# A change to a kernel

A Trainium2 kernel in raw Bass. Each change is traced through the code before it is run; then its result is given, and at the end why.

## The inputs

From the reference program:

~~~python
D_MODEL = 1024
BATCH = 1
SEQ = 1024
DEPTH = 2
N_EVEN = (DEPTH + 1) // 2
N_ODD = DEPTH // 2
MLA_HEADS = 8
MLA_NOPE = 64
MLA_ROPE = 32
MLA_V = 64
MLA_Q_RANK = 256
MLA_KV_RANK = 128
MLA_COLS = MLA_Q_RANK + MLA_KV_RANK + MLA_ROPE
MLA_SCALE = (MLA_NOPE + MLA_ROPE) ** -0.5
Q_BLOCK = 128
GDN_HEADS = 8
GDN_DK = 64
GDN_DV = 64
GDN_CONV = 4
GDN_CHUNK = 64
GDN_QKV = GDN_HEADS * (2 * GDN_DK + GDN_DV)
GDN_COLS = GDN_QKV + 2 * GDN_HEADS + GDN_HEADS * GDN_DV
HY_IN = MLA_COLS + GDN_COLS
HY_MIX = MLA_HEADS * MLA_V + GDN_HEADS * GDN_DV
RET_HEADS = 8
RET_DK = D_MODEL // RET_HEADS
RET_DV = 2 * D_MODEL // RET_HEADS
RET_CHUNK = 128
RET_IN = RET_HEADS * (2 * RET_DK + 2 * RET_DV)
RET_MIX = RET_HEADS * RET_DV
N_GROUPS = 4
EXPERTS_PER_GROUP = 8
N_EXPERTS = N_GROUPS * EXPERTS_PER_GROUP
TOP_K_IN_GROUP = 2
EXPERT_FF = 512
MOE_BLOCK = 128
ROPE_BASE = 10000.0
LN_EPS = 1e-5
RMS_EPS = 1e-6
DEEPNORM_ALPHA = (2.0 * DEPTH) ** 0.25
N_MOD = 6
~~~

The reference program's inputs, by name, type and shape:

~~~text
x: float32 [1, 1024, 1024]
c: float32 [1, 1024]
positions: int32 [1, 1024]
ada_w: float32 [2, 1024, 6144]
ada_b: float32 [2, 6144]
ln_mix_g: float32 [2, 1024]
ln_mix_b: float32 [2, 1024]
ln_ffn_g: float32 [2, 1024]
ln_ffn_b: float32 [2, 1024]
hy_w_in: float32 [1, 1024, 2480]
mla_q_norm: float32 [1, 256]
mla_w_uq: float32 [1, 256, 768]
mla_kv_norm: float32 [1, 128]
mla_w_ukv: float32 [1, 128, 1024]
gdn_conv_w: float32 [1, 4, 1536]
gdn_a_log: float32 [1, 8]
gdn_dt_bias: float32 [1, 8]
gdn_norm: float32 [1, 64]
hy_w_out: float32 [1, 1024, 1024]
ret_w_in: float32 [1, 1024, 6144]
ret_gn_g: float32 [1, 2048]
ret_gn_b: float32 [1, 2048]
ret_w_out: float32 [1, 2048, 1024]
moe_w_group: float32 [2, 1024, 4]
moe_b_group: float32 [2, 4]
moe_w_expert: float32 [2, 1024, 32]
moe_b_expert: float32 [2, 32]
moe_w_gate: float32 [2, 32, 1024, 512]
moe_w_up: float32 [2, 32, 1024, 512]
moe_w_down: float32 [2, 32, 512, 1024]
~~~

## The kernel

This version passes the check below. Parts that the changes do not touch are left out, as marked.

~~~python
import math
from contextlib import ExitStack
import numpy as np
import concourse.bass as bass
from concourse import mybir
from concourse.alu_op_type import AluOpType as ALU
P = 128
D = 1024
T = 1024
NT = T // P
KD = D // P
DEPTH = 2
NMOD = 6
# ... lines 14 to 17 left out
HEADS = 8
# ... lines 19 to 21 left out
MLA_SCALE = QD ** -0.5
# ... lines 23 to 27 left out
RDK, RDV = 128, 256
RET_MIX = HEADS * RDV
NG, EPG = 4, 8
NE = NG * EPG
# ... lines 32 to 35 left out
NFREQ = RDK // 2
NVEC = DEPTH * NMOD
FIRST = 2
# ... lines 39 to 43 left out
class Chain:
    def __init__(self, eng, sem, base=0):
        self.eng, self.sem, self.base, self.n = eng, sem, base, 0
# ... lines 47 to 52 left out
class Program:
    def __init__(self, nc, io):
        self.nc, self.io = nc, io
        self.keep = ExitStack()
        self.stages, self.left, self.cleared = 0, [], []
    def sb(self, ctx, name, shape, dt=F32):
        return ctx.enter_context(self.nc.sbuf_tensor(name, shape, dt))
    def ps(self, ctx, name, shape, dt=F32):
        return ctx.enter_context(self.nc.psum_tensor(name, shape, dt))
    def sems(self, ctx, tag, *names):
        while self.cleared and self.cleared[0][0] < self.stages:
            for h in self.cleared.pop(0)[1]:
                self.nc.release_semaphore(h)
        got = [self.nc.alloc_semaphore(f"{tag}_{n}") for n in names]
        ctx.callback(self.left.extend, got)
        return got
# ... lines 69 to 82 left out
def ada_panel(io, v, kk):
    layer, m = v // NMOD, v % NMOD
    return io["ada_w"][layer, kk * P:(kk + 1) * P, m * D:(m + 1) * D]
def constants(g, x):
    nc, io = g.nc, g.io
    k = g.keep
    g.ident = g.sb(k, "ident", [P, P])
    g.ones = g.sb(k, "ones", [P, P])
    g.upto = g.sb(k, "upto", [P, P])
    g.before = g.sb(k, "before", [P, P])
# ... lines 93 to 96 left out
    g.cols = g.sb(k, "cols", [P, P])
# ... lines 98 to 102 left out
    with ExitStack() as ctx:
        rows = g.sb(ctx, "rows", [P, P])
# ... lines 105 to 109 left out
        turn = g.sb(ctx, "turn", [P, NT, NFREQ])
# ... lines 111 to 119 left out
        w_in = g.sems(ctx, "c", *[f"w_in{i}" for i in range(FIRST * KD)])
# ... lines 121 to 228 left out
class Turn:
    def __init__(self, g, ctx, tag, layer, which):
        self.g = g
        self.pt = [g.ps(ctx, f"{tag}_pt{i}", [P, 512]) for i in range(2)]
        self.turned, self.act_out, self.dve_out = g.sems(ctx, tag, "turned", "act_out", "dve_out")
        self.shift, self.scale = g.mod[:, layer, 3 * which, :], g.mod[:, layer, 3 * which + 1, :]
# ... lines 235 to 242 left out
    def scalar(self, act, t, out):
        act.wait_ge(self.turned, 2 * t + 1)
        for kk in range(4):
            ins = act.activation(out[:, kk, :], self.pt[0][:, kk * P:(kk + 1) * P], ACT.Identity,
                                 bias=self.shift[:, kk:kk + 1], scale=self.scale[:, kk:kk + 1])
        ins.then_inc(self.act_out, 1)
    def vector(self, dve, t, out):
        dve.wait_ge(self.turned, 2 * t + 2)
        for kk in range(4, 8):
# ... lines 252 to 272 left out
def bc(ap, shape):
    return ap.to_broadcast(list(shape))
class GatedDelta:
    def __init__(self, g, ctx):
        sb = lambda name, shape: g.sb(ctx, "gd_" + name, shape)
        self.qkvT = sb("qkvT", [P, CT, T])
        self.beta = sb("beta", [P, NT, HEADS])
        self.gcol = sb("gcol", [P, NT, HEADS])
        self.ek = sb("ek", [P, NT, HEADS])
        self.egs = sb("egs", [P, NT, HEADS // 2])
        self.rows_dram = g.nc.dram_tensor("gd_rows", [NT * HEADS, P], F32).ap()
        self.inv_dram = [[g.nc.dram_tensor(f"gd_inv{k}{u}", [P, HEADS * 64], F32).ap() for u in range(2)] for k in range(2)]
        self.low_dram = [g.nc.dram_tensor(f"gd_low{u}", [64, 256], F32).ap() for u in range(2)]
def gdn_convolve(g, o, d):
    nc, io = g.nc, g.io
    w_dram = io["hy_w_in"][0].rearrange("(k p) n -> p k n", p=P)
    H = HEADS
    NQK = 2 * H * GD // P
    with ExitStack() as ctx:
# ... lines 292 to 294 left out
        rn = [g.sb(ctx, f"gc_rn{u}", [P, T]) for u in range(2)]
# ... lines 296 to 302 left out
        rows = g.sb(ctx, "gc_rows", [NT * H, P])
# ... lines 304 to 312 left out
        w_in = g.sems(ctx, "gc", "w_in0", "w_in1")
# ... lines 314 to 348 left out
        def _(pe):
            def sums(m):
# ... lines 351 to 468 left out
def hybrid_inputs(g, o):
    nc, io = g.nc, g.io
# ... lines 471 to 476 left out
    with ExitStack() as ctx:
# ... lines 478 to 483 left out
        sums = [latT[:, i, :] for i in range(2)]
# ... lines 485 to 499 left out
        b_in, = g.sems(ctx, "hi", "b_in")
# ... lines 501 to 619 left out
        def _(dve):
# ... lines 621 to 669 left out
            for t in range(NT):
                dve.wait_ge(qd, t + 1)
                for c0, heads in ((0, range(0, 5)), (512, range(5, 8))):
# ... lines 673 to 677 left out
                    last = Chain(dve, qrope, ch.n)
# ... lines 679 to 682 left out
def attention(g, o):
    nc, io = g.nc, g.io
    NB = T // P
# ... lines 686 to 689 left out
    with ExitStack() as ctx:
# ... lines 691 to 704 left out
        (w_in, krok, staged, kd, qd, kok, qok, scored, maxed, probs, turned, pTok, pv, topd, invd, normed, oTd, oTok) = g.sems(
            ctx, "at", "w_in", "krok", "staged", "kd", "qd", "kok", "qok", "scored", "maxed", "probs", "turned", "pTok",
            "pv", "topd", "invd", "normed", "oTd", "oTok")
# ... lines 708 to 781 left out
        def _(act):
            for u in range(2):
                act.copy(kT[u][NOPE:QD, :], o.krT[:, :]).then_inc(krok, 1)
            with act.Fori(0, PAIR) as m:
                for u in range(2):
                    act.wait_ge(kd, m * 2 + (u + 1))
                    act.copy(kT[u][0:NOPE, :], sc[0][0:NOPE, :]).then_inc(kok, 1)
                for n, (u, i) in enumerate(ITEMS):
                    act.wait_ge(maxed, m * NI + n + 1)
                    act.wait_ge(turned, m * NH + (upto_item[n - 2] if n >= 2 else 0))
                    act.activation(p[n % 2][:, 0:(i + 1) * P], sc[n % 2][:, 0:(i + 1) * P], ACT.Exp,
                                   bias=nmax[:, n:n + 1], scale=MLA_SCALE, accum_out=tot[:, n:n + 1]).then_inc(probs, 1)
                act.wait_ge(oTd, m + 1)
                act.copy(o.mixT[:, bass.ds(m, 1), :].rearrange("p a t -> p (a t)"), sc[0][:, :]).then_inc(oTok, 1)
        @block.vector
        def _(dve):
# ... lines 798 to 803 left out
            with dve.Fori(0, PAIR) as m:
# ... lines 805 to 809 left out
                for n, (u, i) in enumerate(ITEMS):
                    for b in range(i // 4 + 1):
                        h = HALVES.index((n, b))
                        nb = min(4, i + 1 - 4 * b)
                        dve.wait_ge(turned, m * NH + h + 1)
# ... lines 815 to 826 left out
def delta_rule(g, o, d):
    nc = g.nc
    H, C, B = HEADS, P, 16
    W = H * GD
    with ExitStack() as ctx:
        sb = lambda name, shape, dt=F32: g.sb(ctx, "dr_" + name, shape, dt)
# ... lines 833 to 850 left out
        bank = [g.ps(ctx, f"dr_b{i}", [P, 512]) for i in range(8)]
# ... lines 852 to 854 left out
        S = dict(zip(names, g.sems(ctx, "dr", *names)))
        grow_in, h_in, low_out, u_in, inv_out, inv_in = (
            g.sems(ctx, "dr", f"{n}0", f"{n}1") for n in ("grow_in", "h_in", "low_out", "u_in", "inv_out", "inv_in"))
# ... lines 858 to 870 left out
        def _(sp):
            def decays_in(c):
# ... lines 873 to 875 left out
                sp.dma_start(dec[b][:, :, :], grow[c].partition_broadcast(P)).then_inc(grow_in[b], 16)
            def heads_in(c):
# ... lines 878 to 880 left out
                for i in range(2):
                    sp.dma_start(eh[b][64 * i:64 * i + 64, :, :], growh[c, i].partition_broadcast(64)).then_inc(h_in[b], 16)
# ... lines 883 to 933 left out
        def _(pool):
# ... lines 935 to 967 left out
            def joins(c):
                pool.wait_ge(S["ltd"], 2 * c + 2)
                for k in range(2):
                    if c >= 2:
                        pool.wait_ge(S["pmm"], 3 * (c - 2) + k + 1)
                    for i in range(2):
# ... lines 974 to 976 left out
                        pool.tensor_tensor(LM[k][c % 2][q, :, :], LT[c % 3][q, :, q],
                                           bc(join[k][q, :].unsqueeze(1), [64, H, 64]), ALU.mult).then_inc(S["lms"], 1)
                pool.wait_ge(S["lms"], 4 * c + 4)
            def by_decay(c):
                pool.wait_ge(S["hexp"], c + 1)
                for dst, at, readers, done in ((kg, H // 2, "kgm", "kgd"), (qg, 0, "qgm", "qgd")):
                    if c >= 2:
                        pool.wait_ge(S[readers], c - 1)
                    pool.tensor_tensor(dst[c % 2][:, :, :], d.qkvT[:, at:at + H // 2, tok(c)], eh[c % 2][:, :, :], ALU.mult)\
                        .then_inc(S[done], 1)
            def gated(c):
# ... lines 988 to 1003 left out
        def _(pe):
# ... lines 1005 to 1012 left out
            def first_products(l, k):
# ... lines 1014 to 1019 left out
                quarters(bank[0], LM[k][l % 2], Td[l % 2]).then_inc(S["pmm"], 1)
            def second_products(l, k):
# ... lines 1022 to 1026 left out
                quarters(bank[0], Sd[l % 2], Pm).then_inc(S["tw"], 1)
                quarters(bank[2], Pm, Sd[l % 2]).then_inc(S["wt"], 1)
# ... lines 1029 to 1052 left out
            def tokens(b):
                wait("atd", 2 * b)
                for n, (at, done) in enumerate(((4, "turnk"), (8, "turnv"))):
                    for m in range(4):
                        mm = pe.transpose(bank[4 + n][:, m * C:(m + 1) * C], d.qkvT[:, at + m, tok(b)], g.ident[:, :])
                    mm.then_inc(S[done], 1)
# ... lines 1059 to 1074 left out
            def scores(b, src, done):
# ... lines 1076 to 1083 left out
                mm.then_inc(S[done], 1)
# ... lines 1085 to 1138 left out
        def _(act):
            wait = lambda name, n: act.wait_ge(S[name], n)
            def products(l, k):
                wait("pmm", 3 * l + k + 1)
                q = slice(64, 128) if k == 2 else slice(0, 128)
                act.copy(Pm[q, :, :].rearrange("p h c -> p (h c)"), bank[0][q, :]).then_inc(S["pmd"], 1)
            def values(b):
# ... lines 1146 to 1148 left out
                act.copy(f8(v[b % 3]), bank[5][:, :]).then_inc(S["vd"], 1)
            def output(r):
                wait("yT", r + 1)
                act.copy(o.mixT[:, 4:8, tok(r)], bank[6][:, :].rearrange("p (m c) -> p m c", c=C)).then_inc(S["mixd"], 1)
# ... lines 1153 to 1165 left out
            def corner(l):
# ... lines 1167 to 1169 left out
                act.mul(SF[l % 2][0:64, :, 64:128], w8(bank[2][0:64, :]), -1.0).then_inc(S["s12d"], 1)
# ... lines 1171 to 1199 left out
        def _(dve):
# ... lines 1201 to 1214 left out
            def updates(l, k):
                wait("tw", 2 * l + k + 1)
                dve.tensor_tensor(f8(Td[l % 2]), f8(Td[l % 2]), bank[0][:, :], ALU.subtract).then_inc(S["tsub"], 1)
                wait("wt", 2 * l + k + 1)
                if k == 0:
                    dve.tensor_tensor(f8(Sd[l % 2]), f8(Sd[l % 2]), bank[2][:, :], ALU.subtract).then_inc(S["ssub"], 1)
# ... lines 1221 to 1227 left out
            def new_values(r):
                wait("txm", r + 1)
                wait("kvm", r)
                dve.tensor_tensor(vn[:, :, :], w8(bank[7][:, :]), col(d.beta[:, r, :], P), ALU.mult).then_inc(S["vnd"], 1)
# ... lines 1232 to 1264 left out
            def output_norm(r):
                wait("orsd", r + 1)
                for i in range(2):
                    dve.tensor_tensor(y[r % 2][:, i::2, :], w8(bank[1 + 2 * i][:, 0:W // 2]),
                                      bc(ors[:, i::2].unsqueeze(2), [P, H // 2, GD]), ALU.mult).then_inc(S["yd"], 1)
# ... lines 1270 to 1301 left out
class Hybrid:
    def __init__(self, g, ctx):
        self.mixT = g.sb(ctx, "mixT0", [P, KD, T])
        self.ab = g.sb(ctx, "gdn_ab", [P, NT, 2 * HEADS])
        self.gate = g.sb(ctx, "gdn_gate", [P, NT, HEADS * GD])
# ... lines 1307 to 1311 left out
class ResidualNorm:
    def __init__(self, g, ctx, tag, x_dram, out_dram, layer, gate, gain, bias, NX, NZ, turn):
        self.NX, self.NZ, self.turn = NX, NZ, turn
        self.g, self.x_dram, self.out_dram = g, x_dram, out_dram
        self.gain_row, self.bias_row = gain, bias
        self.gate = g.mod[:, layer, gate, :]
        sb = lambda name, shape: g.sb(ctx, f"{tag}_{name}", shape)
        self.gate_b = sb("gate_b", [P, D])
        self.gain_b = sb("gain_b", [P, D])
        self.bias_b = sb("bias_b", [P, D])
        self.diag = sb("diag", [P, KD, P])
        self.x = [sb(f"x{i}", [P, D]) for i in range(self.NX)]
        self.z = [sb(f"z{i}", [P, D]) for i in range(self.NZ)]
        self.stats = sb("stats", [P, NT, 2, 6])
        self.mv = sb("mv", [P, NT, 2])
        self.rstd = sb("rstd", [P, NT])
        self.nmr = sb("nmr", [P, NT])
        names = "rows diagd gated gatec zmul zsum stat moments rooted rstdd nmrd normed gained done".split()
        self.S = dict(zip(names, g.sems(ctx, tag, *names)))
        self.x_in = g.sems(ctx, tag, *[f"x_in{i}" for i in range(self.NX)])
        self.stored = g.sems(ctx, tag, *[f"stored{i}" for i in range(self.NZ)])
    def load_rows(self, sp):
        sp.dma_start(self.gain_b[:, :], self.gain_row.partition_broadcast(P)).then_inc(self.S["rows"], 16)
        sp.dma_start(self.bias_b[:, :], self.bias_row.partition_broadcast(P)).then_inc(self.S["rows"], 16)
# ... lines 1336 to 1340 left out
    def store(self, sp, t):
        sp.wait_ge(self.S["done"], t + 1)
# ... lines 1343 to 1354 left out
    def gate_diag(self, dve):
        for kk in range(KD):
            dve.tensor_scalar(self.diag[:, kk, :], self.g.ident[:, :], self.gate[:, kk:kk + 1], None, ALU.mult)\
                .then_inc(self.S["diagd"], 1)
    def gate_rows(self, pe, banks):
        pe.wait_ge(self.S["diagd"], KD)
        for half in range(2):
            mm = pe.matmul(banks[:, half * 512:(half + 1) * 512], self.g.ones[:, :],
                           self.diag[:, 4 * half:4 * half + 4, :], start=True, stop=True)
        mm.then_inc(self.S["gated"], 1)
    def gate_copy(self, act, banks):
        act.wait_ge(self.S["gated"], 1)
        act.copy(self.gate_b[:, :], banks[:, :]).then_inc(self.S["gatec"], 1)
    def vector(self, dve, ready, y):
        for t in range(NT):
# ... lines 1370 to 1373 left out
            if t:
                self.turn.vector(dve, t - 1, self.g.columns(t - 1))
        self.turn.vector(dve, NT - 1, self.g.columns(NT - 1))
    def sum_and_moments(self, dve, t, y):
        S, z = self.S, self.z[t % self.NZ]
        if t == 0:
            dve.wait_ge(S["gatec"], 1)
        if t >= self.NZ:
            dve.wait_ge(self.stored[t % self.NZ], 16 * (t // self.NZ))
            dve.wait_ge(self.turn.turned, 2 * (t - self.NZ + 1))
        dve.tensor_tensor(z[:, :], y, self.gate_b[:, :], ALU.mult).then_inc(S["zmul"], 1)
        dve.wait_ge(S["zmul"], t + 1)
# ... lines 1386 to 1396 left out
        S, r = self.S, self.rstd[:, t:t + 1]
        dve.wait_ge(S["rooted"], t + 1)
        dve.reciprocal(r, r).then_inc(S["rstdd"], 1)
        dve.wait_ge(S["rstdd"], t + 1)
        dve.scalar_tensor_tensor(out=self.nmr[:, t:t + 1], in0=self.mv[:, t, 0:1], scalar=-1.0, in1=r,
                                 op0=ALU.mult, op1=ALU.mult).then_inc(S["nmrd"], 1)
    def apply_gain(self, dve, t):
        S, z = self.S, self.z[t % self.NZ]
        if t == 0:
# ... lines 1406 to 1412 stand in the diff
            act.wait_ge(S["moments"], 2 * t + 2)
            act.activation(self.rstd[:, t:t + 1], self.rstd[:, t:t + 1], ACT.Sqrt).then_inc(S["rooted"], 1)
            act.wait_ge(S["nmrd"], t + 1)
            act.activation(z[:, :], z[:, :], ACT.Identity, bias=self.nmr[:, t:t + 1],
# ... lines 1417 to 1422 stand in the diff
        self.turn.tensor(pe, t, self.z[t % self.NZ])
    def pool(self, pool, t):
        S, z = self.S, self.z[t % self.NZ]
        if t == 0:
# ... lines 1427 to 1433 stand in the diff
        rn = ResidualNorm(g, ctx, tag, x_dram, out_dram, layer, 2, io["ln_mix_g"][layer], io["ln_mix_b"][layer],
# ... lines 1435 to 1440 stand in the diff
        wr = w.rearrange("(k p) n -> p k n", p=P)
        @block.sync
# ... lines 1443 to 1448 stand in the diff
            rn.gate_rows(pe, py[2])
            for t in range(NT):
                if t == 2:
                    pe.wait_ge(rn.S["gatec"], 1)
                if t >= 3:
                    pe.wait_ge(rn.S["zmul"], t - 2)
                for kk in range(nk):
                    for half in range(2):
                        if t == 0 and half == 0 and kk % 4 == 0:
                            pe.wait_ge(w_in[kk // 4], 16)
                        mm = pe.matmul(py[t % 3][:, half * 512:(half + 1) * 512], mixT[:, kk, t * P:(t + 1) * P],
                                       ws[:, kk, half * 512:(half + 1) * 512], start=(kk == 0), stop=(kk == nk - 1))
# ... lines 1461 to 1475 stand in the diff
                rn.pool(pool, t)
class RetentionWeights:
    def __init__(self, g, ctx):
        self.w = [ctx.enter_context(g.nc.sbuf_tensor(f"ret_w{u}", [P, KD, 2 * RDK + 2 * RDV], F32, side="right"))
                  for u in range(2)]
        self.w_in = g.sems(ctx, "ret", "w_in0", "w_in1")
        w_dram = g.io["ret_w_in"][0].rearrange("(k p) n -> p k n", p=P)
        self.parts = []
        at = off = 0
        for width in (RDK, RDK, RDV, RDV):
            cols = w_dram[:, :, at:at + HEADS * width].rearrange("p k (h n) -> p k h n", n=width)
            self.parts.append((off, width, cols))
            at += HEADS * width
            off += width
    def load(self, sp, h):
        for off, width, cols in self.parts:
            sp.dma_start(self.w[h % 2][:, :, off:off + width], cols[:, :, h, :]).then_inc(self.w_in[h % 2], 16)
# ... lines 1493 to 1495 left out
def retention(g, mixT, rw):
    nc, io = g.nc, g.io
    STEPS = HEADS * NT
    HK = RDK // 2
# ... lines 1500 to 1502 left out
    with ExitStack() as ctx:
        sb = lambda name, shape, dt=F32: g.sb(ctx, f"ret_{name}", shape, dt)
        w, w_in = rw.w, rw.w_in
        gain = sb("gain", [P, HEADS, RDV])
        bias = sb("bias", [P, HEADS, RDV])
# ... lines 1508 to 1532 left out
        S = dict(zip(names, g.sems(ctx, "ret", *names)))
        block = g.stage(ctx)
        before = lambda s: max(s, 0)
        after = lambda s: s + 1
# ... lines 1537 to 1542 left out
        def _(pool):
            pool.iota(place_i[:, :], [[1, 1]], base=1, channel_multiplier=1).then_inc(S["placed"], 1)
            for h in range(HEADS):
                pool.memset(rate[:, 0, h:h + 1], lg[h]).then_inc(S["placed"], 1)
                pool.memset(rate[:, 1, h:h + 1], -lg[h]).then_inc(S["placed"], 1)
                pool.memset(chunk_decay[:, h:h + 1], math.exp(RDK * lg[h])).then_inc(S["placed"], 1)
            pool.wait_ge(S["rows"], 32)
            for s in range(STEPS):
# ... lines 1551 to 1554 left out
                pool.tensor_tensor(zb, zb, bias[:, h, :], ALU.add).then_inc(S["gained"], 1)
# ... lines 1556 to 1558 left out
        def _(pe):
            def project(s):
                h, t = s // NT, s % NT
                if t == 0:
                    pe.wait_ge(w_in[h % 2], 64 * (h // 2 + 1))
# ... lines 1564 to 1568 left out
            def project_gate(s):
                h, t = s // NT, s % NT
                pe.wait_ge(S["gated"], before(s - 1))
# ... lines 1572 to 1575 left out
            def turn(s):
# ... lines 1577 to 1580 left out
                mm.then_inc(S["turned"], 1)
# ... lines 1582 to 1595 left out
            def turn_back(s):
# ... lines 1597 to 1600 left out
                mm.then_inc(S["back"], 1)
# ... lines 1602 to 1615 left out
        def _(act):
            act.dma_start(gain[:, :, :].rearrange("p h n -> p (h n)"), io["ret_gn_g"][0].partition_broadcast(P))\
                .then_inc(S["rows"], 16)
            act.dma_start(bias[:, :, :].rearrange("p h n -> p (h n)"), io["ret_gn_b"][0].partition_broadcast(P))\
                .then_inc(S["rows"], 16)
# ... lines 1621 to 1633 left out
            def take_gate(s):
                act.wait_ge(S["gates"], after(s))
                act.wait_ge(S["gained"], max(3 * (s - 3), 0))
                act.activation(gate[s % 4][:, :], p_gate[s % 2][:, 0:RDV], ACT.Silu).then_inc(S["gated"], 1)
# ... lines 1638 to 1643 left out
            def take_turned(s):
                act.wait_ge(S["turned"], after(s))
# ... lines 1646 to 1648 left out
            def take_back(s):
                h, t = s // NT, s % NT
                act.wait_ge(S["back"], after(s))
# ... lines 1652 to 1665 left out
        def _(dve):
            dve.wait_ge(S["placed"], 1 + 3 * HEADS)
# ... lines 1668 to 1673 left out
            def rope(s):
# ... lines 1675 to 1680 left out
                x1, x2 = x[:, :, 0:HK], x[:, :, HK:RDK]
                ta, tb = tmp[0][:, :, :], tmp[1][:, :, :]
                ch.mark(dve.tensor_tensor(ta, x1, cos, ALU.mult))
                ch.do(dve.tensor_tensor(tb, x2, sin, ALU.mult))
                ch.do(dve.tensor_tensor(out[:, :, 0:HK], ta, tb, ALU.subtract))
                ch.mark(dve.tensor_tensor(ta, x1, sin, ALU.mult))
                ch.do(dve.tensor_tensor(tb, x2, cos, ALU.mult))
# ... lines 1688 to 1705 left out
            def centre(s):
                dve.wait_ge(S["roots"], after(s))
                dve.wait_ge(S["back"], before(s - 3))
# ... lines 1709 to 1717 left out
                if 0 <= s - 1 < STEPS:
                    mask(s - 1)
class Routing:
    def __init__(self, g, ctx, tag):
        self.weight = g.sb(ctx, f"{tag}_weight", [P, NT, 2])
        self.gate = g.sb(ctx, f"{tag}_gate", [P, D // 2])
        self.dest = g.sb(ctx, f"{tag}_dest", [P, 2, NBLK], I32)
        self.token = g.sb(ctx, f"{tag}_token", [P, NBLK + QUAD], I32)
# ... lines 1726 to 1740 stand in the diff
        tok = sb("tok", [P, 2, NT])
        low_half = sb("low_half", [P, 1])
        slot = sb("slot", [P, NT, 2], I32)
        pairf = sb("pairf", [P, NBLK])
        diag = sb("diag", [P, KD, P])
        gm, gs, gi, m1, m2, i1, i2, ex, tw = (sb(n, [P, NT]) for n in "gm gs gi m1 m2 i1 i2 ex tw".split())
        t4, g1h = sb("t4", [P, NT, NG]), sb("g1h", [P, NT, NG])
        t32 = sb("t32", [P, NT, NG, EPG])
        es, t8 = sb("es", [P, NT, EPG]), sb("t8", [P, NT, EPG])
        O = [sb(f"O{i}", [P, NT, NE]) for i in range(2)]
        C = sb("C", [P, NT, NE])
        Cp = sb("Cp", [P, NT + 1, NE])
        cnt, nb, cum, zero, more = (sb(n, [P, NE]) for n in "cnt nb cum zero more".split())
        rsel, far, eid = (sb(n, [P, NT, 2]) for n in "rsel far eid".split())
        rank = sb("rank", [P, NT, NE])
        st = sb("st", [P, NT, NE])
# ... lines 1757 to 1759 left out
        A = [sb(f"A{i}", [P, P]) for i in range(2)]
        B = [sb(f"B{i}", [P, NBLK]) for i in range(2)]
        NX = NBLK - NE
        be = sb("be", [1, NX, NE])
        bes = sb("bes", [1, NBLK])
        tokf = sb("tokf", [P, NBLK + QUAD])
        usf = sb("usf", [1, 2])
        pl = g.ps(ctx, f"{tag}_pl", [P, 512])
# ... lines 1768 to 1785 stand in the diff
            pool.iota(iota_i[:, :], [[1, P]], base=0, channel_multiplier=0).then_inc(S["iotas"], 1)
            pool.iota(tok_i[:, :], [[P, NT]], base=1, channel_multiplier=1).then_inc(S["iotas"], 1)
            pool.tensor_tensor(diag[:, :, :], bc(g.ident[:, :].unsqueeze(1), [P, KD, P]),
# ... lines 1789 to 1800 stand in the diff
                               stop=True, skip_group_check=True)
            mm.then_inc(S["gated"], 1)
            pe.wait_ge(S["onehot"], 1)
            pe.matmul(pr[:, 0:NT * NE], g.before[:, :], C[:, :, :], start=True, stop=False)
            pe.matmul(pr[:, 0:NT * NE], g.ones[:, :], Cp[:, 0:NT, :], start=False, stop=True)
            pe.matmul(pr[:, NT * NE:(NT + 1) * NE], g.ones[:, :], Cp[:, NT, :], start=True, stop=True)\
                .then_inc(S["ranked"], 1)
            for n in range(2 * NT):
                pe.wait_ge(S["hit"], 2 * n + 2)
                pe.matmul(pk[:, 0:NBLK], A[n % 2][:, :], B[n % 2][:, :], start=(n == 0), stop=(n == 2 * NT - 1))\
                    .then_inc(S["placed"], 1)
            pe.wait_ge(S["paired"], 1)
            for s_ in range(2):
                for c in range(2):
                    mm = pe.matmul(pl[c * 64:c * 64 + 64, s_ * NBLK:(s_ + 1) * NBLK], g.ident[:, s_ * 64:s_ * 64 + 64],
                                   pairf[:, :], start=True, stop=True, skip_group_check=True)
            mm.then_inc(S["dealt"], 1)
        @block.scalar
        def _(act):
            act.wait_ge(S["grp"], 1)
            act.activation(t4[:, :, :], t4[:, :, :], ACT.Exp).then_inc(S["gexp"], 1)
            act.wait_ge(S["diff"], 1)
            act.activation(ex[:, :], ex[:, :], ACT.Exp).then_inc(S["dexp"], 1)
            act.wait_ge(S["gated"], 1)
            act.copy(r.gate[:, :], pgate[:, :]).then_inc(S["gatec"], 1)
        @block.vector
        def _(dve):
            ch = Chain(dve, S["steps"])
            tt = lambda out, a, b, op: ch.do(dve.tensor_tensor(out, a, b, op))
# ... lines 1830 to 1832 left out
            c3 = lambda ap, n: bc(ap.unsqueeze(2), [P, NT, n])
            def first_of(idx, v, top, n, t):
                tt(t, v, c3(top, n), ALU.is_lt)
                ch.do(dve.scalar_tensor_tensor(out=t, in0=t, scalar=BIG, in1=bc(iota[:, 0:n].unsqueeze(1), [P, NT, n]),
                                               op0=ALU.mult, op1=ALU.add))
                red(idx, t, ALU.min)
            dve.wait_ge(S["iotas"], 2)
            ch.do(dve.tensor_copy(iota[:, :], iota_i[:, :]))
            ch.do(dve.tensor_copy(tok[:, 0, :], tok_i[:, :]))
            ts(tok[:, 1, :], tok[:, 0, :], float(T), None, ALU.add)
# ... lines 1843 to 1852 stand in the diff
            first_of(gi[:, :], G, gm[:, :], NG, g1h[:, :, :])
            dve.tensor_tensor(t4[:, :, :], G, c3(gm[:, :], NG), ALU.subtract).then_inc(S["grp"], 1)
            tt(g1h[:, :, :], bc(iota[:, 0:NG].unsqueeze(1), [P, NT, NG]), c3(gi[:, :], NG), ALU.is_equal)
            for q in range(NG):
                tt(t32[:, :, q, :], E[:, :, q, :], bc(g1h[:, :, q:q + 1], [P, NT, EPG]), ALU.mult)
            red(es[:, :, :], t32[:, :, :, :].rearrange("p t g e -> p t e g"), ALU.add)
            red(m1[:, :], es[:, :, :], ALU.max)
            first_of(i1[:, :], es[:, :, :], m1[:, :], EPG, t8[:, :, :])
            tt(t8[:, :, :], bc(iota[:, 0:EPG].unsqueeze(1), [P, NT, EPG]), c3(i1[:, :], EPG), ALU.is_equal)
# ... lines 1862 to 1865 left out
            dve.tensor_tensor(ex[:, :], m2[:, :], m1[:, :], ALU.subtract).then_inc(S["diff"], 1)
            dve.wait_ge(S["gexp"], 1)
            red(gs[:, :], t4[:, :, :], ALU.add)
            ch.do(dve.reciprocal(gs[:, :], gs[:, :]))
            dve.wait_ge(S["dexp"], 1)
            ts(tw[:, :], ex[:, :], 1.0, None, ALU.add)
            ch.do(dve.reciprocal(tw[:, :], tw[:, :]))
            tt(r.weight[:, :, 0], gs[:, :], tw[:, :], ALU.mult)
            tt(r.weight[:, :, 1], r.weight[:, :, 0], ex[:, :], ALU.mult)
            for k, idx in enumerate((i1, i2)):
# ... lines 1876 to 1878 left out
                tt(O[k][:, :, :], bc(iota[:, 0:NE].unsqueeze(1), [P, NT, NE]), c3(idx[:, :], NE), ALU.is_equal)
            tt(C[:, :, :], O[0][:, :, :], O[1][:, :, :], ALU.add)
            for t in range(NT):
                tt(Cp[:, t + 1, :], Cp[:, t, :], C[:, t, :], ALU.add)
            dve.sem_inc(S["onehot"], 1)
            dve.wait_ge(S["ranked"], 1)
            ch.do(dve.tensor_copy(rank[:, :, :].rearrange("p t e -> p (t e)"), pr[:, 0:NT * NE]))
            ch.do(dve.tensor_copy(cnt[:, :], pr[:, NT * NE:(NT + 1) * NE]))
            ts(nb[:, :], cnt[:, :], P + 0.5, None, ALU.is_gt)
            for m in range(2, T // P):
# ... lines 1889 to 1891 left out
            tt(more[:, :], cum[:, :], nb[:, :], ALU.subtract)
            tt(more[:, :], more[:, :], iota[:, 0:NE], ALU.subtract)
            ts(more[:, :], more[:, :], float(NE - 1), float(P), ALU.add, ALU.mult)
# ... lines 1895 to 1909 left out
            for n in range(2 * NT):
                t, k = n // 2, n % 2
                if n >= 2:
                    dve.wait_ge(S["placed"], n - 1)
                dve.tensor_scalar(A[n % 2][:, :], iota[:, :], lo[:, t, k:k + 1], tok[:, k, t:t + 1], ALU.is_equal,
                                  ALU.mult).then_inc(S["hit"], 1)
                dve.tensor_scalar(B[n % 2][:, :], iota[:, 0:NBLK], hi[:, t, k:k + 1], None, ALU.is_equal)\
                    .then_inc(S["hit"], 1)
# ... lines 1918 to 1926 left out
            dve.wait_ge(S["placed"], 2 * NT)
            ts(r.full[:, :], pk[64:65, 0:NBLK], 0.5, None, ALU.is_gt)
            ts(pairf[:, :], pk[:, 0:NBLK], 0.5, float(4 * PAIRS), ALU.is_lt, ALU.mult)
            dve.scalar_tensor_tensor(out=pairf[:, :], in0=pk[:, 0:NBLK], scalar=-1.0, in1=pairf[:, :],
                                     op0=ALU.add, op1=ALU.add).then_inc(S["paired"], 1)
            dve.wait_ge(S["paired"], 1)
# ... lines 1933 to 1936 left out
            dve.wait_ge(S["dealt"], 1)
            ts(r.dest[:, :, :].rearrange("p s n -> p (s n)"), pl[:, 0:2 * NBLK], 2.0, low_half[:, 0:1], ALU.mult, ALU.add)
class ExpertWeights:
    AHEAD = 3
    def __init__(self, g, ctx, tag, layer):
        io = g.io
        self.g, self.ctx, self.tag = g, ctx, tag
        self.gu = [g.sb(ctx, f"{tag}_gu{u}", [P, 2, KD, FF]) for u in range(self.AHEAD)]
        self.d = [g.sb(ctx, f"{tag}_d{u}", [P, FF // P, D]) for u in range(2)]
        self.gu_in = g.sems(ctx, tag, *[f"gu_in{u}" for u in range(QUAD)])
        self.d_in = g.sems(ctx, tag, "d_in0", "d_in1")
        self.gate_w = io["moe_w_gate"][layer].rearrange("e (p k) f -> e p k f", p=P)
        self.up_w = io["moe_w_up"][layer].rearrange("e (p k) f -> e p k f", p=P)
        self.down_w = io["moe_w_down"][layer].rearrange("e (h p j) n -> e h p j n", p=P, j=2)
# ... lines 1951 to 1965 left out
def experts(g, tag, r, ew, x_dram, y_dram, layer):
    nc, io = g.nc, g.io
# ... lines 1968 to 1973 left out
    with ExitStack() as ctx:
        sb = lambda name, shape, dt=F32: g.sb(ctx, f"{tag}_{name}", shape, dt)
# ... lines 1976 to 1988 left out
        S = dict(zip(names, g.sems(ctx, tag, *names)))
        pairs = {n: g.sems(ctx, tag, n + "0", n + "1") for n in "idxd didxd x_in stored".split()}
# ... lines 1991 to 2069 left out
        def _(pe):
            def turn(m, u):
# ... lines 2072 to 2103 left out
            def downs(m, u, second):
                k, b = turns(m, u, 0)
                pe.wait_ge(ew.d_in[b], k * 32 + 32)
# ... lines 2107 to 2114 left out
            def gates(m, u, second):
                pe.wait_ge(ew.gu_in[u], m * 32 + 32)
# ... lines 2117 to 2153 left out
        def _(act):
            def take(m, u):
# ... lines 2156 to 2158 left out
                for j in range(4):
                    ins = act.activation(xT[u % 2][:, j, :], px[0][:, j * P:(j + 1) * P], ACT.Identity,
                                         bias=shift[:, j:j + 1], scale=scale[:, j:j + 1])
# ... lines 2162 to 2182 left out
        def _(dve):
# ... lines 2184 to 2191 left out
            def hidden(m, u):
                for s, (silu, done) in enumerate((("silu_a", "hid_a"), ("silu_b", "hid_b"))):
                    dve.wait_ge(S[silu], m * QUAD + (u + 1))
                    reach(dve, S["ht"], m * QUAD + u)
                    dve.tensor_tensor(hid[s][:, :], hs[s][:, :], pgu[s][:, FH:FF], ALU.mult).then_inc(S[done], 1)
# ... lines 2197 to 2202 left out
            def half_copy(m, u):
                k, b = turns(m, u, 0)
                reach(dve, pairs["stored"][b], k * 32)
                for s, (down, done) in enumerate((("down_a", "ya"), ("down_b", "yb"))):
                    dve.wait_ge(S[down], m * QUAD + (u + 1))
                    dve.tensor_tensor(y[b][:, s, :], pd[s][:, :], r.gate[:, :], ALU.mult).then_inc(S[done], 1)
# ... lines 2209 to 2216 left out
            with dve.Fori(1, quads_used(dve)) as m:
                for u in range(QUAD):
                    back = (m, u - 1) if u else (m - 1, QUAD - 1)
# ... lines 2220 to 2226 left out
def combine(g, tag, r, y_dram, x_dram, out_dram, layer, ahead=None):
    nc, io = g.nc, g.io
    NR, NB = 4, 3
    with ExitStack() as ctx:
        sb = lambda name, shape: g.sb(ctx, f"{tag}_{name}", shape)
        gain_b, bias_b = sb("gain_b", [P, D]), sb("bias_b", [P, D])
        x = [sb(f"x{b}", [P, D]) for b in range(NR)]
        rows = [[sb(f"r{k}_{b}", [P, D]) for b in range(NR)] for k in range(2)]
        z = [sb(f"z{b}", [P, D]) for b in range(NR)]
        weights = sb("weights", [P, NT, 2, P])
# ... lines 2237 to 2239 left out
        py = [g.ps(ctx, f"{tag}_py{i}", [P, D]) for i in range(NB)]
        turn = Turn(g, ctx, f"{tag}t", layer + 1, 0) if ahead else None
        names = "vec_in weighed summed stat moments rooted rstdd nmrd normed gained done".split()
        S = dict(zip(names, g.sems(ctx, tag, *names)))
        r_in = g.sems(ctx, tag, *[f"r_in{b}" for b in range(NR)])
        stored = g.sems(ctx, tag, *[f"stored{b}" for b in range(NR)])
        block = g.stage(ctx)
        @block.sync
        def _(sp):
            for t in range(NT):
                if t >= NR:
                    sp.wait_ge(S["summed"], t - NR + 1)
                for k in range(2):
                    sp.dma_start(rows[k][t % NR][:, :], y_dram[k * T + t * P:k * T + (t + 1) * P, :])\
                        .then_inc(r_in[t % NR], 16)
                sp.dma_start(x[t % NR][:, :], x_dram[t * P:(t + 1) * P, :]).then_inc(r_in[t % NR], 16)
                if t == 1:
                    sp.dma_start(gain_b[:, :], io["ln_ffn_g"][layer].partition_broadcast(P)).then_inc(S["vec_in"], 16)
                    sp.dma_start(bias_b[:, :], io["ln_ffn_b"][layer].partition_broadcast(P)).then_inc(S["vec_in"], 16)
# ... lines 2259 to 2261 left out
        def _(pe):
            pe.wait_ge(S["weighed"], 2 * NT + 1)
            for t in range(NT):
                pe.wait_ge(r_in[t % NR], 48 * (t // NR + 1))
                if t >= NB:
                    pe.wait_ge(S["normed"], t - NB + 1)
                for half in range(2):
                    cols = slice(half * 512, (half + 1) * 512)
# ... lines 2270 to 2273 left out
                if turn and t >= 3:
                    pe.wait_ge(S["done"], t - 2)
                    turn.tensor(pe, t - 3, z[(t - 3) % NR])
            if turn:
                for t in range(NT - 3, NT):
                    pe.wait_ge(S["done"], t + 1)
                    turn.tensor(pe, t, z[t % NR])
        @block.vector
        def _(dve):
            dve.tensor_scalar(alpha[:, :], g.ident[:, :], ALPHA, None, ALU.mult).then_inc(S["weighed"], 1)
# ... lines 2284 to 2287 left out
            for n in range(NT + 3):
                if n < NT:
                    t = n
                    dve.wait_ge(S["summed"], t + 1)
                    for half in range(2):
                        dve.bn_stats(stats[:, t, half, :], py[t % NB][:, half * 512:(half + 1) * 512]).then_inc(S["stat"], 1)
# ... lines 2294 to 2305 left out
                if 0 <= n - 2 < NT:
# ... lines 2307 to 2310 left out
                    dve.tensor_tensor(z[t % NR][:, :], z[t % NR][:, :], gain_b[:, :], ALU.mult).then_inc(S["gained"], 1)
                if turn and n >= 3:
                    turn.vector(dve, n - 3, g.columns(n - 3))
        @block.scalar
        def _(act):
            for n in range(NT + 3):
# ... lines 2317 to 2319 left out
                if 1 <= n <= NT:
                    t = n - 1
                    act.wait_ge(S["nmrd"], t + 1)
                    if t >= NR:
                        act.wait_ge(stored[t % NR], 16 * (t // NR))
                        if turn:
                            act.wait_ge(turn.turned, 2 * (t - NR + 1))
                    act.activation(z[t % NR][:, :], py[t % NB][:, :], ACT.Identity, bias=nmr[:, t:t + 1],
                                   scale=rstd[:, t:t + 1]).then_inc(S["normed"], 1)
                if turn and n >= 3:
                    turn.scalar(act, n - 3, g.columns(n - 3))
        @block.gpsimd
        def _(pool):
            pool.wait_ge(S["vec_in"], 32)
            for t in range(NT):
                pool.wait_ge(S["gained"], t + 1)
                pool.tensor_tensor(z[t % NR][:, :], z[t % NR][:, :], bias_b[:, :], ALU.add).then_inc(S["done"], 1)
                pool.wait_ge(S["done"], t + 1)
# ... lines 2338 to 2349 stand in the diff
        combine(g, f"{tag}c", r, g.y_dram, x_dram, out_dram, layer, ahead)
    return ahead
def turned_rows(g, ctx, tag):
    g.hT = ctx.enter_context(g.nc.sbuf_tensor(f"hT_{tag}", [P, KD, T], F32, side="right"))
def build(nc, io, out):
    g = Program(nc, io)
    x = io["x"].rearrange("b s d -> (b s) d")
    x1, x2, x3 = (nc.dram_tensor(n, [T, D], F32).ap() for n in ("x1", "x2", "x3"))
    g.y_dram = nc.dram_tensor("expert_rows", [PAIRS, D], F32).ap()
    mix0, ffn0, mix1, ffn1 = (ExitStack() for _ in range(4))
    def retention_ahead():
        turned_rows(g, mix1, "mix1")
        return RetentionWeights(g, mix1)
    with g.keep:
        xctx = ExitStack()
        turned_rows(g, mix0, "mix0")
        g.xin = xctx.enter_context(nc.sbuf_tensor("m0_xin", [P, NT, D], F32, side="right"))
        g.x_in, = g.sems(xctx, "m0", "x_all")
        constants(g, x)
        with ExitStack() as mixer:
            modulate(g, "m0", 0, 0)
            xctx.close()
            o = Hybrid(g, mixer)
            with ExitStack() as ctx:
                o.attention_inputs(g, ctx)
                hybrid_inputs(g, o)
                attention(g, o)
            with ExitStack() as ctx:
                d = GatedDelta(g, ctx)
                gdn_convolve(g, o, d)
# ... lines 2380 to 2394 stand in the diff
        "mla_q_norm", "mla_w_uq", "mla_kv_norm", "mla_w_ukv", "gdn_conv_w", "gdn_a_log", "gdn_dt_bias", "gdn_norm",
        "hy_w_out", "ret_w_in", "ret_gn_g", "ret_gn_b", "ret_w_out", "moe_w_group", "moe_b_group", "moe_w_expert",
        "moe_b_expert", "moe_w_gate", "moe_w_up", "moe_w_down"]
def kernel(**inputs):
    import numpy as _np
    import concourse.bacc as _bacc
    from concourse import mybir as _mybir
    from concourse.bass_utils import run_bass_kernel_spmd as _run
    nc = _bacc.Bacc("TRN2", target_bir_lowering=False, num_devices=1)
    arrays, io = {}, {}
    for name in _INS:
        a = _np.ascontiguousarray(inputs[name])
        arrays[f"in_{name}_dram"] = a
        io[name] = nc.dram_tensor(f"in_{name}_dram", a.shape, _mybir.dt.from_np(a.dtype), kind="ExternalInput").ap()
    out = nc.dram_tensor("out_0_dram", (1, T, D), _mybir.dt.float32, kind="ExternalOutput").ap()
# ... lines 2410 to 2412 left out
~~~

## The check

Each version is built for the chip and then run in the instruction-level simulator with its race detector on. The run must end, and the outputs must be finite and agree with the reference within bounds. A version can fail by a data race, a semaphore race, a deadlock, NaN or inf, wrong values, a read of memory that it has not written, or a refusal by the build. The simulator fills memory that was never written with NaN and refuses most reads of bytes that still belong to an earlier tile.

## Change 1, to the kernel above

~~~diff
--- before.py
+++ after.py
@@ -1406,7 +1406,7 @@
             dve.wait_ge(S["rows"], 32)
         dve.wait_ge(S["normed"], t + 1)
         dve.tensor_tensor(z[:, :], z[:, :], self.gain_b[:, :], ALU.mult).then_inc(S["gained"], 1)
-    def scalar(self, act):
+    def scalar(self, act, ahead_of_last):
         S = self.S
         for t in range(NT):
             z = self.z[t % self.NZ]
@@ -1417,6 +1417,7 @@
                            scale=self.rstd[:, t:t + 1]).then_inc(S["normed"], 1)
             if t:
                 self.turn.scalar(act, t - 1, self.g.columns(t - 1))
+        ahead_of_last()
         self.turn.scalar(act, NT - 1, self.g.columns(NT - 1))
     def tensor(self, pe, t):
         pe.wait_ge(self.S["done"], t + 1)
@@ -1427,7 +1428,47 @@
             pool.wait_ge(S["rows"], 32)
         pool.wait_ge(S["gained"], t + 1)
         pool.tensor_tensor(z[:, :], z[:, :], self.bias_b[:, :], ALU.add).then_inc(S["done"], 1)
-def mix_out(g, tag, mixT, nk, w, x_dram, out_dram, layer):
+class Router:
+    N = NG + NE
+    def __init__(self, g, ctx, tag, layer):
+        self.g, self.io, self.layer = g, g.io, layer
+        right = lambda name, shape: ctx.enter_context(g.nc.sbuf_tensor(f"{tag}_{name}", shape, F32, side="right"))
+        self.w, self.bias = right("w", [P, KD, self.N]), right("bias", [P, self.N])
+        self.L = right("L", [P, NT, self.N])
+        self.w_in, self.b_in, self.sums, self.copied, self.back, self.done = g.sems(
+            ctx, tag, "w_in", "b_in", "sums", "copied", "back", "done")
+    def loads(self, sp):
+        io, layer = self.io, self.layer
+        sp.dma_start(self.bias[:, 0:NG], io["moe_b_group"][layer].partition_broadcast(P)).then_inc(self.b_in, 16)
+        sp.dma_start(self.bias[:, NG:self.N], io["moe_b_expert"][layer].partition_broadcast(P)).then_inc(self.b_in, 16)
+        with self.g.nc.allow_non_contiguous_dma(reason="the group logits' weights, 16 bytes a row"):
+            sp.dma_start(self.w[:, :, 0:NG], io["moe_w_group"][layer].rearrange("(k p) n -> p k n", p=P))\
+                .then_inc(self.w_in, 16)
+            sp.dma_start(self.w[:, :, NG:self.N], io["moe_w_expert"][layer].rearrange("(k p) n -> p k n", p=P))\
+                .then_inc(self.w_in, 16)
+    def sum_tiles(self, pe, bank, first, last):
+        if first == 0:
+            pe.wait_ge(self.w_in, 32)
+        cols = slice(first * P, last * P)
+        for kk in range(KD):
+            mm = pe.matmul(bank[0:self.N, cols], self.w[:, kk, :], self.g.hT[:, kk, cols], start=(kk == 0), stop=(kk == KD - 1))
+        mm.then_inc(self.sums, 1)
+    def copy_tiles(self, act, n, out, bank, first, last):
+        cols = slice(first * P, last * P)
+        act.wait_ge(self.sums, n)
+        act.copy(out[:, cols], bank[0:self.N, cols]).then_inc(self.copied, 1)
+    def turn_tiles(self, pe, n, bank, rows, first, last):
+        pe.wait_ge(self.copied, n)
+        for t in range(first, last):
+            mm = pe.transpose(bank[:, t * self.N:(t + 1) * self.N], rows[:, t * P:(t + 1) * P],
+                              self.g.ident[0:self.N, 0:self.N])
+        mm.then_inc(self.back, 1)
+    def add_bias(self, dve, bank):
+        dve.wait_ge(self.b_in, 32)
+        dve.wait_ge(self.back, 3)
+        dve.tensor_tensor(self.L[:, :, :], bank[:, 0:NT * self.N].rearrange("p (t n) -> p t n", n=self.N),
+                          bc(self.bias[:, :].unsqueeze(1), [P, NT, self.N]), ALU.add).then_inc(self.done, 1)
+def mix_out(g, tag, mixT, nk, w, x_dram, out_dram, layer, router):
     nc, io = g.nc, g.io
     with ExitStack() as ctx:
         turn = Turn(g, ctx, f"{tag}t", layer, 1)
@@ -1435,6 +1476,7 @@
                           NX=16 // nk + 1, NZ=16 // nk + 2, turn=turn)
         ws = g.sb(ctx, f"{tag}_w", [P, nk, D])
         py = [g.ps(ctx, f"{tag}_py{i}", [P, D]) for i in range(3)]
+        logit_rows = rn.diag[0:router.N, :, :].rearrange("n k p -> n (k p)")
         proj, = g.sems(ctx, tag, "proj")
         w_in = g.sems(ctx, tag, *[f"w_in{i}" for i in range(nk // 4)])
         block = g.stage(ctx)
@@ -1443,6 +1485,7 @@
         def _(sp):
             for c in range(nk // 4):
                 sp.dma_start(ws[:, 4 * c:4 * c + 4, :], wr[:, 4 * c:4 * c + 4, :]).then_inc(w_in[c], 16)
+            router.loads(sp)
             rn.traffic(sp)
         @block.tensor
         def _(pe):
@@ -1461,15 +1504,29 @@
                 mm.then_inc(proj, 1)
                 if t:
                     rn.tensor(pe, t - 1)
+            pe.wait_ge(rn.turn.act_out, NT - 1)
+            pe.wait_ge(rn.turn.dve_out, NT - 1)
+            pe.wait_ge(rn.S["zmul"], NT - 1)
+            router.sum_tiles(pe, py[2], 0, 4)
+            router.sum_tiles(pe, py[2], 4, NT - 1)
+            router.turn_tiles(pe, 1, py[0], logit_rows, 0, 4)
+            router.turn_tiles(pe, 2, py[0], logit_rows, 4, NT - 1)
             rn.tensor(pe, NT - 1)
+            pe.wait_ge(rn.turn.act_out, NT)
+            pe.wait_ge(rn.turn.dve_out, NT)
+            router.sum_tiles(pe, py[2], NT - 1, NT)
+            router.turn_tiles(pe, 3, py[0], logit_rows, NT - 1, NT)
         @block.vector
         def _(dve):
             rn.gate_diag(dve)
             rn.vector(dve, proj, py)
+            router.add_bias(dve, py[0])
         @block.scalar
         def _(act):
             rn.gate_copy(act, py[2])
-            rn.scalar(act)
+            rn.scalar(act, lambda: [router.copy_tiles(act, n + 1, logit_rows, py[2], a, b)
+                                    for n, (a, b) in enumerate(((0, 4), (4, NT - 1)))])
+            router.copy_tiles(act, 3, logit_rows, py[2], NT - 1, NT)
         @block.gpsimd
         def _(pool):
             for t in range(NT):
@@ -1726,15 +1783,12 @@
         self.full = g.sb(ctx, f"{tag}_full", [1, NBLK], I32)
         self.expert = g.sb(ctx, f"{tag}_expert", [1, NBLK], I32)
         self.used = g.sb(ctx, f"{tag}_used", [1, 2], I32)
-def route(g, tag, r, layer, ew):
+def route(g, tag, r, layer, ew, L):
     nc, io = g.nc, g.io
     NR = NG + NE
     BIG = 99.0
     with ExitStack() as ctx:
         sb = lambda name, shape, dt=F32: g.sb(ctx, f"{tag}_{name}", shape, dt)
-        w = sb("w", [P, KD, NR])
-        bias = sb("bias", [P, NR])
-        L = sb("L", [P, NT, NR])
         iota_i = sb("iota_i", [P, P], I32)
         tok_i = sb("tok_i", [P, NT], I32)
         iota = sb("iota", [P, P])
@@ -1768,18 +1822,11 @@
         pr = g.ps(ctx, f"{tag}_pr", [P, 512])
         pk = g.ps(ctx, f"{tag}_pk", [P, 512])
         pgate = g.ps(ctx, f"{tag}_pgate", [P, 512])
-        names = "w_in b_in iotas logits steps grp gexp diff dexp onehot ranked hit placed paired dealt diagd gated gatec".split()
+        names = "iotas steps grp gexp diff dexp onehot ranked hit placed paired dealt diagd gated gatec".split()
         S = dict(zip(names, g.sems(ctx, tag, *names)))
         block = g.stage(ctx)
         @block.sync
         def _(sp):
-            sp.dma_start(bias[:, 0:NG], io["moe_b_group"][layer].partition_broadcast(P)).then_inc(S["b_in"], 16)
-            sp.dma_start(bias[:, NG:NR], io["moe_b_expert"][layer].partition_broadcast(P)).then_inc(S["b_in"], 16)
-            with nc.allow_non_contiguous_dma(reason="the group logits' weights, 16 bytes a row"):
-                sp.dma_start(w[:, :, 0:NG], io["moe_w_group"][layer].rearrange("(k p) n -> p k n", p=P))\
-                    .then_inc(S["w_in"], 16)
-                sp.dma_start(w[:, :, NG:NR], io["moe_w_expert"][layer].rearrange("(k p) n -> p k n", p=P))\
-                    .then_inc(S["w_in"], 16)
             ew.first_loads(sp)
         @block.gpsimd
         def _(pool):
@@ -1789,12 +1836,6 @@
                                bc(g.mod[:, layer, 5, :].unsqueeze(2), [P, KD, P]), ALU.mult).then_inc(S["diagd"], 1)
         @block.tensor
         def _(pe):
-            pe.wait_ge(S["w_in"], 32)
-            for t in range(NT):
-                for kk in range(KD):
-                    mm = pe.matmul(pl[:, t * NR:(t + 1) * NR], g.hT[:, kk, t * P:(t + 1) * P], w[:, kk, :],
-                                   start=(kk == 0), stop=(kk == KD - 1))
-            mm.then_inc(S["logits"], 1)
             pe.wait_ge(S["diagd"], 1)
             for c in range(2):
                 mm = pe.matmul(pgate[c * 64:c * 64 + 64, :], g.ones[:, 0:64], diag[:, 4 * c:4 * c + 4, :], start=True,
@@ -1843,10 +1884,6 @@
             ts(low_half[:, :], tok[:, 0, 0:1], P // 2 + 0.5, None, ALU.is_gt)
             ch.do(dve.memset(zero[:, :], 0.0))
             ch.do(dve.memset(Cp[:, 0, :], 0.0))
-            dve.wait_ge(S["b_in"], 32)
-            dve.wait_ge(S["logits"], 1)
-            tt(L[:, :, :], pl[:, 0:NT * NR].rearrange("p (t n) -> p t n", n=NR), bc(bias[:, :].unsqueeze(1), [P, NT, NR]),
-               ALU.add)
             G = L[:, :, 0:NG]
             E = L[:, :, NG:NR].rearrange("p t (g e) -> p t g e", e=EPG)
             red(gm[:, :], G, ALU.max)
@@ -2338,12 +2375,12 @@
                 pool.dma_start(out_dram[t * P:(t + 1) * P, :], z[t % NR][:, :]).then_inc(stored[t % NR], 16)
             for b in range(NR):
                 pool.wait_ge(stored[b], 16 * (NT // NR))
-def moe(g, tag, x_dram, out_dram, layer, turned, following=None):
+def moe(g, tag, x_dram, out_dram, layer, turned, router, following=None):
     with ExitStack() as ctx:
         r = Routing(g, ctx, tag)
         with ExitStack() as ectx:
             ew = ExpertWeights(g, ectx, f"{tag}w", layer)
-            route(g, f"{tag}r", r, layer, ew)
+            route(g, f"{tag}r", r, layer, ew, router.L)
             turned.close()
             experts(g, f"{tag}e", r, ew, x_dram, g.y_dram, layer)
         ahead = following() if following else None
@@ -2380,15 +2417,17 @@
                 mix0.close()
                 delta_rule(g, o, d)
             turned_rows(g, ffn0, "ffn0")
-            mix_out(g, "mo0", o.mixT, KD, io["hy_w_out"][0], x, x1, 0)
-        ahead = moe(g, "f0", x1, x2, 0, ffn0, retention_ahead)
+            router = Router(g, ffn0, "f0l", 0)
+            mix_out(g, "mo0", o.mixT, KD, io["hy_w_out"][0], x, x1, 0, router)
+        ahead = moe(g, "f0", x1, x2, 0, ffn0, router, retention_ahead)
         with ExitStack() as mixer:
             mixT = g.sb(mixer, "mixT1", [P, RET_MIX // P, T])
             retention(g, mixT, ahead)
             mix1.close()
             turned_rows(g, ffn1, "ffn1")
-            mix_out(g, "mo1", mixT, RET_MIX // P, io["ret_w_out"][0], x2, x3, 1)
-        moe(g, "f1", x3, out.rearrange("b s d -> (b s) d"), 1, ffn1)
+            router = Router(g, ffn1, "f1l", 1)
+            mix_out(g, "mo1", mixT, RET_MIX // P, io["ret_w_out"][0], x2, x3, 1, router)
+        moe(g, "f1", x3, out.rearrange("b s d -> (b s) d"), 1, ffn1, router)
     g.clear_left()
     nc.all_engine_barrier()
 _INS = ["x", "c", "positions", "ada_w", "ada_b", "ln_mix_g", "ln_mix_b", "ln_ffn_g", "ln_ffn_b", "hy_w_in",
~~~

### Trace

1. The diff, hunk by hunk.
- `ResidualNorm.scalar` takes `ahead_of_last` and calls it after the tile loop, before the last `turn.scalar`.
- New class `Router`: SBUF `w` [128,8,36], `bias` [128,36] and `L` [128,8,36] on the right side; semaphores w_in, b_in, sums, copied, back, done.
- `mix_out`: `logit_rows` is a view of `rn.diag` on partitions 0-35. SP gets `router.loads`.
- PE gets sums into `py[2]` and transposes into `py[0]`. ACT gets three copies, DVE gets `add_bias`.
- `route`: w, bias, L, their loads, the logits matmuls and the bias add go; `L` becomes a parameter.
- `moe` and `build`: the router is created in `ffn0`/`ffn1` after `turned_rows`, then passed on.

2. PSUM ownership. `pt` is two tiles of [P,512], one bank each; `py` is three tiles of [P,1024], two banks each: 8 banks in all. Projection tile t uses `py[t % 3]`: t=5 uses py[2], t=6 py[0], t=7 py[1]. Is py[2] or py[0] still being read by DVE when the sums begin? The read is `dve.tensor_tensor(z[:, :], y, self.gate_b...)` incrementing zmul, one per tile. `pe.wait_ge(rn.S["zmul"], NT - 1)` waits for 7, so tiles 0 to 6 have been read. py[1] is not touched. Both targets are free. ACT's early `gate_copy` read of py[2] was already awaited at t == 2.

3. hT readiness. Sums 1 and 2 read columns 0:512 and 512:896, that is tiles 0 to 6. PE waits act_out >= 7 and dve_out >= 7. `Turn.scalar` increments act_out once per tile, on its last activation. The increment in `Turn.vector` is left out; a single increment per tile is the symmetric reading. Sum 3 reads 896:1024 after waits for 8. No unwritten column is read.

4. Deadlock walk at the end. PE leaves its loop after `rn.tensor(pe, 6)`, so turned is 14. For act_out 7, ACT at t=7 needs moments 16 and nmrd 8; both come from DVE, whose input is proj 8, already issued. Then `turn.scalar(6)` needs turned 13: met. DVE reaches `turn.vector(6)` after tile 7's gain, which needs normed 8, and ACT issues that before `turn.scalar(6)`. For z reuse at t=7 with NZ=3 (nk=16), DVE needs turned 10: met. PE then runs sums 1 and 2.

5. Continuing: ACT's `ahead_of_last` waits sums 1, then 2; PE supplies both without waiting on ACT between them. PE `turn_tiles` waits copied 1, then 2. Then `rn.tensor(pe, 7)` waits done 8 from Pool, which depends on gained 8, issued before DVE's turn of tile 6. ACT `turn.scalar(7)` waits turned 15, reached through that tensor call. Then act_out 8, dve_out 8, sum 3, ACT's copy 3, transpose 3, back 3, `add_bias`. DVE enters `add_bias` only after `turn.vector(7)`, so dve_out 8 does not depend on it. No cycle appears.

6. Bank conflicts. Sum 1 writes py[2] columns 0:512, its first bank; sum 2 writes 512:896, its second. ACT copy 1 reads the first bank while PE writes the second: different banks. Could sum 3, which also lands in the second bank, meet ACT copy 2 still reading it? PE's `turn_tiles(pe, 2, ...)` with `pe.wait_ge(self.copied, n)` comes earlier on the same queue, so copy 2 has completed. Sum 3's start flag clears that bank's bits, but the Trainium skill's PSUM page says bits are cleared and not data, and columns 512:896 are already copied anyway. Closed.

7. py[0]: the transposes write columns t*36 to (t+1)*36, up to 288 of 512, all in one bank. DVE reads only after back reaches 3; ACT does not read it. During this time the two sum banks and `pt` are elsewhere.

8. `logit_rows` aliases `diag`. PE reads diag in `gate_rows` at the start; ACT overwrites it only after sums >= 1, a PE increment issued after that, and PE matmuls complete in program order by the skill's TensorE page. DVE wrote diag before diagd reached KD. PE transposes columns 0:512 while ACT copy 2 writes 512:896: disjoint. Copy 3 writes 896:1024 and its reader waits copied 3.

9. Shapes. Matmul: lhsT [128,36], rhs [128,512], [128,384] or [128,128], out [36,n]. Each fits one bank. Transpose: in [36,128], identity [36,36], out [128,36]. `add_bias`: [128,8,36] from PSUM plus a broadcast SBUF bias, one PSUM input only. All are fp32, from partition 0. The result is h·w + b with token on the partition, as the removed code had it: values agree up to rounding.

10. Loads. w_in gets 16+16 and PE waits 32; b_in gets 16+16 and DVE waits 32. Each wait is for the full total, so no partial completion can satisfy it. These two new waits replace the ones removed from `route`.

11. Removed waits in `route`. `pl` is now first written by the dealt matmuls, which write both 64-row halves and both column parts before DVE reads them after dealt. Is `L` complete when DVE reads it in `route`, given that nothing waits `done`? The stage boundary lines are left out. In the code before the change, the last tile's hT writes by DVE and ACT were read by PE in `route` with only w_in waited, so the boundary had to order completed DVE writes; L relies on the same ordering. The chain before `red(gm...)` still ends with `ch.do(... Cp ...)`.

12. Lifetime. `turned.close()` frees hT, w, bias and L after `route`; `G` and `E` are read only inside `route`. The right side is stacked hT then router, both in one context, and `retention_ahead` allocates afterwards. Router's semaphores leave by the same callback as those of `RetentionWeights` in `mix1`.

13. Space in layer 1's `mix_out`: mixT1 65536, ws 65536, hT 32768, gate/gain/bias rows 12288, diag 4096, x 2*4096 = 8192, z 3*4096 = 12288, small stats 512: 201216. Four square constants and cols add 2560, mod 384 if it holds 2*6*8 columns: 204160. Router adds 1152+144+1152 = 2448, or 2464 padded: 206624. Usable space is about 208 KiB = 212992 by the skill's SBUF page, leaving 6368 for left-out constants. Two rotary tables of 2048 each would leave about 2 KiB. The other left-out lines of `constants` cannot be summed, so this remains the one open margin. In `route`, the same tensors only change side.

14. Weighing. No printed line shows a race, a cycle or an unwritten read. The riskiest new access is sum 3 into py[2]'s second bank, closed by the copied >= 2 wait in `turn_tiles`. The remaining risk is an allocation refusal in layer 1's `mix_out`, possible but not shown. The forecast is that the version passes.

Verdict before the run: it passes the check (chance of passing: 82 in 100).

### Result

The version passed the check.

## Why change 1 passed

A near version was refused by the build:

~~~text
AssertionError: ran out of SBUF while allocating tensor mo1_logit_rows (dt.float32[36, 1024]); need 4096B, have 736B (base=193376, top=194112)
  line 2449, in kernel: build(nc, io, out)
  line 2429, in build: mix_out(g, "mo1", mixT, RET_MIX // P, io["ret_w_out"][0], x2, x3, 1, router)
  line 1479, in mix_out: logit_rows = g.sb(ctx, f"{tag}_logit_rows", [router.N, T])
  line 59, in sb: return ctx.enter_context(self.nc.sbuf_tensor(name, shape, dt))
~~~

From that version to this one:

~~~diff
--- before.py
+++ after.py
@@ -1477,5 +1477,5 @@
         ws = g.sb(ctx, f"{tag}_w", [P, nk, D])
         py = [g.ps(ctx, f"{tag}_py{i}", [P, D]) for i in range(3)]
-        logit_rows = g.sb(ctx, f"{tag}_logit_rows", [router.N, T])
+        logit_rows = rn.diag[0:router.N, :, :].rearrange("n k p -> n (k p)")
         proj, = g.sems(ctx, tag, "proj")
         w_in = g.sems(ctx, tag, *[f"w_in{i}" for i in range(nk // 4)])
~~~

SBUF is nearly full during layer 1's `mix_out`. There `mixT1` and `ws` take 65536 bytes a partition each, and the router adds `w`, `bias` and `L` on the right side (1152 + 144 + 1152 bytes). The logit rows need a further [36, 1024] float32 area, 4096 bytes on each partition.

The near version allocated it with `g.sb(ctx, f"{tag}_logit_rows", [router.N, T])`, and the build stopped: "need 4096B, have 736B (base=193376, top=194112)". It was 3360 bytes short.

This version takes no new space for the logit rows: `logit_rows = rn.diag[0:router.N, :, :].rearrange("n k p -> n (k p)")`. `diag` is [P, KD, P], also 4096 bytes a partition, so the view has the needed [36, 1024] shape.

The reuse is safe because `diag` is dead by then. `gate_diag` writes it, and `gate_rows` reads it with PE matmuls before the projections. ACT's first overwrite waits in `copy_tiles` on `sums`, which a later PE matmul increments; the TensorE page of the Trainium skill says matmuls complete in program order. The sums' targets are free through `pe.wait_ge(rn.S["zmul"], NT - 1)`, and the single-tile sum follows the wait on `copied` in `turn_tiles`.

The space rule comes from the message; the ordering comes from the code and the skill page.

On a chip. No chip run of this version is shown, and a pass in the simulator leaves that open.

The trace in hindsight. Step 8 decided it: it orders the overwrite of `diag` after its last reader. Step 13 left its margin open, and its sums are right for the tensors that it counts. In the message, top=194112 plus hT and the router's three on the right side gives 194112 + 32768 + 2448 = 229328, about 224 KiB. Whether base=193376 includes the 16 KiB that the SBUF page sets aside for DMA descriptors is not printed, so the message does not refute "Usable space is about 208 KiB = 212992". The step's "leaving 6368" is the room before the left-out constants; with everything allocated, the near version had 736 bytes left at that point, less than the "about 2 KiB" that the step supposed. Steps 3 and 11 rested on left-out lines, the `dve_out` increment and the stage boundary; the pass settles both for the simulator.

To carry over. When a change adds a staging buffer to a stage whose SBUF is nearly full, compare its bytes per partition with the space left; if it is laid over an older buffer instead, check that the older buffer's last reader is ordered before the first new write.
